# A change to a kernel

A Trainium2 kernel in raw Bass for eight cores. Each change is traced through the code before it is run; then its result is given, and at the end why.

## The inputs

From the reference program:

~~~python
D_MODEL = 1024
BATCH = 1
SEQ = 1024
DEPTH = 2
DEC_BATCH = 1
DEC_SEQ = 64
PAST_LEN = 2048
CHUNK = 64
D_MIX = D_MODEL
ATTN_WIDTH = D_MIX // 2
RET_WIDTH = D_MIX - ATTN_WIDTH
N_HEADS = 8
HEAD_DIM = ATTN_WIDTH // N_HEADS
N_KV_HEADS = 2
KV_GROUP = N_HEADS // N_KV_HEADS
KV_WIDTH = N_KV_HEADS * HEAD_DIM
IDX_HEADS = 8
IDX_DIM = 64
TOPK_MAX = 256
Q_BLOCK = 128
RET_HEADS = 4
RET_DK = RET_WIDTH // RET_HEADS
RET_DV = RET_WIDTH // RET_HEADS
PLE_DIM = 256
RMS_EPS = 1e-6
NEG_INF = -1e30
ATTN_SCALE = HEAD_DIM ** -0.5
IDX_SCALE = IDX_DIM ** -0.5
IDX_HEAD_SCALE = IDX_HEADS ** -0.5
ROPE_BASE = 10000.0
SPLIT_SIZES = (ATTN_WIDTH, KV_WIDTH, KV_WIDTH, ATTN_WIDTH,
               IDX_HEADS * IDX_DIM, IDX_DIM, IDX_HEADS,
               RET_HEADS * RET_DK, RET_HEADS * RET_DK, RET_HEADS * RET_DV, RET_WIDTH)
D_IN = sum(SPLIT_SIZES)
kernel_name = "hybrid_dsa_retention_stream_step"
_drawn_inputs = setup_inputs
def setup_inputs(seed: int = 0) -> dict:
    key = jax.random.key(seed)
    ks = jax.random.split(key, 20)
    f32 = jnp.float32
    nrm = lambda k, shape, s: jax.random.normal(k, shape, f32) * s
    return {
        "x_prompt": nrm(ks[0], (BATCH, SEQ, D_MODEL), 1.0),
        "x_sample": nrm(ks[1], (DEC_BATCH, DEC_SEQ, D_MODEL), 1.0),
        "cache_k": nrm(ks[2], (DEPTH, DEC_BATCH, PAST_LEN, N_KV_HEADS, HEAD_DIM), 1.0),
        "cache_v": nrm(ks[3], (DEPTH, DEC_BATCH, PAST_LEN, N_KV_HEADS, HEAD_DIM), 1.0),
        "cache_k_idx": nrm(ks[4], (DEPTH, DEC_BATCH, PAST_LEN, IDX_DIM), 1.0),
        "state_ret": nrm(ks[5], (DEPTH, DEC_BATCH, RET_HEADS, RET_DK, RET_DV), 0.5),
        "p_prompt": nrm(ks[6], (DEPTH, BATCH, SEQ, PLE_DIM), 1.0),
        "p_sample": nrm(ks[7], (DEPTH, DEC_BATCH, DEC_SEQ, PLE_DIM), 1.0),
        "w_in": nrm(ks[8], (DEPTH, D_MODEL, D_IN), D_MODEL ** -0.5),
        "w_out": nrm(ks[9], (DEPTH, D_MIX, D_MODEL), D_MIX ** -0.5),
        "norm_g": 1.0 + nrm(ks[10], (DEPTH, D_MODEL), 0.05),
        "q_norm_g": 1.0 + nrm(ks[11], (DEPTH, HEAD_DIM), 0.05),
        "k_norm_g": 1.0 + nrm(ks[12], (DEPTH, HEAD_DIM), 0.05),
        "ret_norm_g": 1.0 + nrm(ks[13], (DEPTH, RET_WIDTH), 0.05),
        "ple_proj": nrm(ks[14], (DEPTH, PLE_DIM, D_MODEL), PLE_DIM ** -0.5),
        "ple_gate": nrm(ks[15], (DEPTH, D_MODEL, D_MODEL), D_MODEL ** -0.5),
        "ple_norm_g": 1.0 + nrm(ks[16], (DEPTH, D_MODEL), 0.05),
    }
def setup_inputs(seed=0):
    import zlib
    import numpy as np
    out = dict(_drawn_inputs(seed))
    spreads = {}
    factors = {'q_norm_g': 8.0, 'ple_norm_g': 4.689}
    for name, (base, spread) in spreads.items():
        noise = np.random.default_rng([zlib.crc32(name.encode()), seed]).standard_normal(out[name].shape)
        drawn = base * np.exp(spread * noise) if base else spread * noise
        out[name] = __import__('jax').numpy.asarray(drawn.astype(out[name].dtype))
    for name, factor in factors.items():
        out[name] = (out[name] * factor).astype(out[name].dtype)
    return out
~~~

## The kernel

This version passes the check below. Parts that the changes do not touch are left out, as marked.

~~~python
from contextlib import ExitStack
import concourse.bass as bass
from concourse import mybir
D = 1024
SEQ, DEC, PAST = 1024, 64, 2048
DEPTH = 2
HEADS, KV, HD = 8, 2, 64
IH = 8
RH, RD = 4, 128
PLE = 256
TOPK = 256
CHUNK = 64
EPS = 1e-6
P = 128
SAMPLE = SEQ // P
TILES = SAMPLE + 1
KT = D // P
# ... lines 18 to 20 left out
H_SCALE, W_SCALE = 16.0, 64.0
# ... lines 22 to 26 left out
AQ, AK, AG, IQ, IK = 0, 512, 768, 1280, 1792
RQ, RK, RV, RG = 1864, 2376, 2888, 3400
KVI = 2 * KV * HD + HD + IH
# ... lines 30 to 34 left out
ROLES = [
# ... lines 36 to 52 left out
        self.filled, self.freed, self.n, self.ap = filled, freed, n, ap
class Ring:
    def __init__(self, aps, sems):
        self.aps, self.sems, self.count = aps, sems, 0
    def next(self):
        i, n = self.count % len(self.aps), self.count // len(self.aps)
        self.count += 1
        return Use(self.sems[i][0], self.sems[i][1], n, self.aps[i])
def heads(ap, n, w):
    return ap.rearrange("p (h d) -> p h d", h=n, d=w)
def build(nc, I, O):
    role = nc.values_load(I["role"][0:1, 0:1], min_val=0, max_val=CORES - 1,
                          skip_runtime_bounds_check_because="the host gives each core its number")
    with ExitStack() as shared:
# ... lines 67 to 71 left out
        PS = shared.enter_context(nc.psum_tensor("PS", [P, 8 * 512], mybir.dt.float32))
# ... lines 73 to 87 left out
        def roles(n):
            core, tiles, own = ROLES[n]
# ... lines 90 to 97 left out
def program(nc, I, O, core, tiles, own_last, PS, lasting, sets, spills):
# ... lines 99 to 101 left out
    bank = [PS[:, 512 * i:512 * i + 512] for i in range(8)]
# ... lines 103 to 105 left out
        def landed(layer, j, n=None):
# ... lines 107 to 110 left out
    n_all = len(tiles)
# ... lines 112 to 115 left out
    def y_landed(layer, j, n=None):
# ... lines 117 to 121 left out
    SCORE_AT, at = {}, 0
# ... lines 123 to 129 left out
    with ExitStack() as ctx:
# ... lines 131 to 135 left out
        SC = sb("SC", [P, max(SCORES, 2 * P + KT * KVI)])
        KIT = sb("KIT", [P, 2 * (PAST + DEC) if sampled else 3 * SEQ])
# ... lines 138 to 143 left out
        U = sb("U", [P, 13312])
# ... lines 145 to 152 left out
        ST = sb("ST", [P, RH, RD])
        wi = sb("wi", [P, n_all, IH])
        wi_pair = sb("wi_pair", [P, IH // 2])
        st = sb("st", [P, 160])
# ... lines 157 to 162 left out
        half = sb("half", [P, 16])
# ... lines 164 to 191 left out
        def weight(layer, c):
            slot = (SLOT_OF_SAMPLE if sampled else SLOT_OF)[layer + c // CHUNKS][c % CHUNKS]
            if slot is None:
                late = SC[:, 2 * P:2 * P + KT * KVI].bitcast(f16)
                return late.rearrange("p (x k n) -> p x k n", x=2, k=KT)
# ... lines 197 to 209 stand in the diff
                stage = staging[n % len(staging)]
                if c == "V":
# ... lines 212 to 231 left out
            def load(sp, n):
                c, k = pieces[n]
                stage, _, _, _ = parts(n)
                if n >= len(staging):
                    before = n - len(staging)
                    name, count = split_to(before + 1)[pool_has(before)]
                    sp.wait_ge(S(name), count)
# ... lines 239 to 247 left out
                sp.dma_start(stage, src).then_inc(s_stage[n % len(staging)], 16)
            def high(act, n):
                stage, hi, _, gain = parts(n)
                act.wait_ge(s_stage[n % len(staging)], 16 * (n // len(staging) + 1))
                nc.scalar.activation(hi, stage, ACT.Copy, scale=gain).then_inc(S("whi"), 1)
            def low(dve, n):
# ... lines 254 to 258 left out
            def low_pool(pool, n):
                if not pool_has(n):
                    return
# ... lines 262 to 268 stand in the diff
            return place[t] * P
        def projection(layer, b, t, c, r, ks=range(KT)):
            w, here, slot = KVI if c == 0 else 512, slice(column(t), column(t) + r), weight(layer, c)
            for k in ks:
                for x, y in ((0, 0), (0, 1), (1, 0)):
                    last = nc.tensor.matmul(b.ap[0:r, 0:w], H16[:, x, k, here], slot[:, y, k, 0:w],
                                            start=k == 0 and x + y == 0, stop=k == KT - 1 and x == 1)
            return last
# ... lines 277 to 286 left out
        def hidden_low(dve, b, t, k0, scale, n, r, apart=False):
            dve.wait_ge(S("hhi"), n + 1)
            for x, y, src in of_bank(b, r, apart):
                last = nc.vector.scalar_tensor_tensor(H16[:, 1, k0 + x:k0 + y, column(t):column(t) + r], src, scale,
                                                      H16[:, 0, k0 + x:k0 + y, column(t):column(t) + r], ALU.mult, ALU.subtract)
            last.then_inc(b.freed, 1)
# ... lines 293 to 303 left out
        for layer in range(DEPTH):
            run_layer = (layer, tiles if layer == 0 else own_last)
            own = run_layer[1]
# ... lines 307 to 314 left out
            solo = gated and n_own == 1
# ... lines 316 to 323 left out
            if not gated:
                S, ring_sems, s_stage = use_set(0)
                Hs = scratch([1024] * 6 + [512] * 4 + [KVI] * 3 + [P] * 7 + [2 * P] * 3)
                HS, HN, JUNK = Hs[0:3], Hs[3:5], Hs[5]
                KVS, KN, KI2, KSQ, KD = Hs[10:13], Hs[13:16], Hs[16:19], Hs[19], Hs[20:23]
                first_pieces = KT if layer == 0 else 0
                load_piece, high, low, low_pool, split_to, n_pieces = splitter(layer, loads[0], Hs[6:10] + [U[:, 12288:12800]],
                                                                           shared_from=None if n_all == 1 else first_pieces)
# ... lines 332 to 337 left out
                rA, rT = Ring(bank[0:2], ring_sems[0:2]), Ring(bank[2:5], ring_sems[2:5])
# ... lines 339 to 360 left out
                with nc.Block() as block:
                    @block.sync
                    def _(sp):
# ... lines 364 to 375 left out
                        first = share(0)[:5]
# ... lines 377 to 418 left out
                                    hidden_high(act, use["T", i, j], tiles[i], 4 * j, H_SCALE, P)
# ... lines 420 to 511 left out
                                    hidden_low(dve, use["T", i, j], tiles[i], 4 * j, H_SCALE, 2 * i + j, P)
# ... lines 513 to 608 left out
            else:
                S, ring_sems, s_stage = use_set(0)
                Hs = scratch([1024] * 7 + [P] * 4 + [512] * 3 + [KVI] * 3 + [40] + [P] * 3 + [2 * P] * 3)
                HS, HN, TH, JUNK = Hs[0:3], Hs[3:5], Hs[5], Hs[6]
                KN, KSQ, stages = Hs[7:10], Hs[10], Hs[11:14] + [U[:, 12288 + 512 * j:12800 + 512 * j] for j in range(2)]
# ... lines 614 to 616 left out
                load_piece, high, low, low_pool, split_to, n_pieces = splitter(layer, loads[0], stages, shared_from=0)
# ... lines 618 to 625 left out
                rA, rT, rG = Ring(bank[1:2], ring_sems[1:2]), Ring(bank[2:5], ring_sems[2:5]), Ring(bank[5:8], ring_sems[5:8])
# ... lines 627 to 643 left out
                with nc.Block() as block:
# ... lines 645 to 729 left out
                    def _(pool):
                        for s in range(n_all + 2):
                            if s >= 2:
# ... lines 733 to 741 left out
                                nc.gpsimd.tensor_scalar(wi[:, gate_order[u]], src[:, 2 * P + HD:KVI], IH ** -0.5, 0.0, ALU.mult, ALU.add).then_inc(S("vki"), 1)
                                pool.wait_ge(S("ksq"), 2 * u + 2)
                                k2 = KSS[:, 2 * u:2 * u + 2]
                                nc.gpsimd.tensor_scalar(k2, k2, 1.0 / HD, EPS, ALU.mult, ALU.add).then_inc(S("krs"), 1)
                                pool.wait_ge(S("krs"), 2 * u + 1)
                                nc.gpsimd.tensor_tensor(KRS[:, 2 * u:2 * u + 2], k2, half[:, 0:2], ALU.pow).then_inc(S("krs"), 1)
                            if s < n_all:
                                pool.wait_ge(S("ss"), s + 1)
                                nc.gpsimd.tensor_scalar(SS[:, s:s + 1], SS[:, s:s + 1], 1.0 / D, EPS, ALU.mult, ALU.add).then_inc(S("pchain"), 1)
                                pool.wait_ge(S("pchain"), s + 1)
                                nc.gpsimd.tensor_tensor(RS[:, s:s + 1], SS[:, s:s + 1], half[:, 0:1], ALU.pow).then_inc(S("rs"), 1)
# ... lines 753 to 755 left out
                    def _(dve):
                        def gated_half(s, j):
# ... lines 758 to 761 left out
                            nc.vector.scalar_tensor_tensor(TH[:, x], TH[:, x], 1.0, PG[s % 2][:, x], ALU.add, ALU.mult).then_inc(S("gth"), 1)
                            dve.wait_ge(S("gth"), 2 * s + j + 1)
# ... lines 764 to 770 stand in the diff
                                dve.wait_ge(S("khi"), u + 1)
                                nc.vector.scalar_tensor_tensor(KI16[1][:, c0:c0 + P], b.ap[:, P:2 * P], I_SCALE, KI16[0][:, c0:c0 + P], ALU.mult, ALU.subtract)
# ... lines 773 to 775 left out
                            if 2 <= s <= n_all + 1:
# ... lines 777 to 796 left out
                                for x in range(2):
                                    last = nc.vector.tensor_copy(KD[u % 3].rearrange("p (g x d) -> p g x d", g=2, x=2)[:, :, x], kn)
# ... lines 799 to 807 stand in the diff
                                if s >= 2:
                                    b = use["T", s - 2, 1]
                                    dve.wait_ge(b.filled, b.n + 1)
                                nc.vector.tensor_scalar(HN[s % 2], HS[s % 3], RS[:, s:s + 1], None, ALU.mult).then_inc(S("hn"), 1)
# ... lines 812 to 814 left out
                    def _(pe):
                        def gate(s, j):
# ... lines 817 to 819 left out
                            projection(0, b, at(s), 10 + j, P).then_inc(b.filled, 1)
# ... lines 821 to 830 left out
                        def keys_and_values(u):
# ... lines 832 to 835 left out
                            if u == 0:
                                for split, count in split_to(KT):
                                    pe.wait_ge(S(split), count)
                            if b.n:
                                pe.wait_ge(b.freed, b.n)
                            projection(layer, b, at(u), 0, P).then_inc(b.filled, 1)
# ... lines 842 to 851 left out
                        for s in range(n_all + 1):
# ... lines 853 to 858 left out
                            elif s:
                                b = first_use(1, 0)
                                projection(layer, b, searched[0], 1, P).then_inc(b.filled, 1)
                            if s >= 1:
# ... lines 863 to 868 stand in the diff
            PREFIX = KIT[:, LMAX // 2:LMAX].bitcast(f16)
            SIGNS = KIT[:, LMAX // 2:LMAX].bitcast(bf16)
# ... lines 871 to 881 left out
            def count_signs(act, first, last, source):
                for n in range(first, last):
# ... lines 884 to 888 left out
                    nc.scalar.activation(SIGNS[:, 0:length(t)], source(k), ACT.Sign, bias=bound(k),
                                         accum_out=tally(k)).then_inc(S("tally"), 1)
# ... lines 891 to 898 left out
            def search_ranks(dve):
                s = S("sc")
                for j, t in enumerate(searched):
                    if j:
                        dve.wait_ge(s, j)
                    nc.vector.tensor_scalar(MARKS[:, 0:length(t)], tile_scores(j), 0.0, -float(TOPK), ALU.is_ge, ALU.add,
                                            accum_out=lost[:, j:j + 1]).then_inc(s, 1)
# ... lines 906 to 959 left out
            def selection(dve, t, marks, prefix, n, k):
# ... lines 961 to 970 left out
                elif k == 1:
                    nc.vector.tensor_scalar(marks, z, th, -float(TOPK), ALU.is_gt, ALU.add, accum_out=lost[:, j:j + 1]).then_inc(s, 1)
# ... lines 973 to 984 left out
            if solo:
                t, last_tile = own[0], n_all - 1
                B, sems_b, _ = use_set(1)
                S, sems_c, s_stage = use_set(2)
                X, T2, XR = U[:, 0:1024], U[:, 1024:2048], [U[:, 2048:3072], U[:, 3072:4096]]
                RVB, RGB, QRT, KRT, INB = [U[:, 4096:4608], U[:, 4608:5120]], U[:, 5120:5632], U[:, 5632:6144], U[:, 6144:6656], U[:, 6656:7168]
                REL = [U[:, 5120:6144], U[:, 6144:7168]]
                M1, AT, QT, GT, TANH = (U[:, at:at + 512] for at in (7168, 7680, 8192, 8704, 9216))
                IQB, IQT, QT = AT.bitcast(f16), GT.bitcast(f16), QT.bitcast(f16)
                PIN, PIN16 = U[:, 9728:9984], U[:, 9984:10240].bitcast(f16).rearrange("p (x n) -> p x n", x=2)
                stages = [U[:, 10624 + 512 * j:11136 + 512 * j] for j in range(5)]
                ident16 = U[:, 13184:13248].bitcast(f16)
                SQ, QF, QN = SC[:, 0:512], SC[:, 512:1024], SC[:, 1024:1536].bitcast(f16)
# ... lines 998 to 1004 stand in the diff
                score = SC[:, SCORE_AT[t]:SCORE_AT[t] + L]
                key_groups = [range(a, min(a + 4, n_all)) for a in range(0, n_all, 4)]
                n_groups = len(key_groups)
                logits = lambda h: KIT[:, SEQ * (h % 3):SEQ * (h % 3) + L]
                def parts_of_query(x):
                    where = lambda g: QN.rearrange("r (h x d) -> r h x d", h=HEADS, x=2)[:, 4 * g:4 * g + 4, x ^ g]
# ... lines 1011 to 1017 stand in the diff
                    ready_at[c] = len(piece_of)
                chunk_of = {"aq": 2, "ag": 3, "rq": 4, "rg": 7, "gate0": 10, "gate1": 11}
                chunk_of.update({f"rk{i}": 5 for i in range(n_all)})
                chunk_of.update({f"rv{i}": 6 for i in range(n_all)})
                slot_user = {7: "aq", 8: "ag", 9: "rq", 10: f"rk{last_tile}", 11: f"rv{last_tile}"}
                order = []
                rounds_done, pieces_done = 0, 0
                def rounds_to(n):
                    nonlocal rounds_done
                    while rounds_done < min(n, BITS):
# ... lines 1028 to 1031 left out
                        if rounds_done == BITS:
                            order.append(("FOUND",))
                def pieces_to(n):
                    nonlocal pieces_done
# ... lines 1036 to 1048 stand in the diff
                atoms, following = [], {}
                def after(n, *steps):
# ... lines 1051 to 1060 stand in the diff
                        atoms[-1].append(("DEC", i))
                    elif name[:2] == "rv":
                        atoms[-1].append(("RVC", i))
                        if i < last_tile:
# ... lines 1065 to 1074 left out
                    elif name == "rq":
                        atoms[-1].append(("DEC", "q"))
                        after(4, ("TQ",))
                        after(5, ("TQC",))
# ... lines 1079 to 1093 stand in the diff
                    nonlocal used_atoms
                    if used_atoms < len(atoms):
# ... lines 1096 to 1104 stand in the diff
                    if used_atoms > SEARCHED:
                        k = SELECT * (used_atoms - SEARCHED - 1) // (CHOSEN - SEARCHED)
                        order += [("SEL", x) for x in range(k, SELECT * (used_atoms - SEARCHED) // (CHOSEN - SEARCHED))]
                for h in range(3):
                    order.append(("QK", h))
# ... lines 1110 to 1118 stand in the diff
                            order.extend(late)
                            late.clear()
                        order.append(("P", e, k))
                        ahead += 1
                        if k == n_groups - 1 and e + 3 < HEADS:
                            order.append(("QK", e + 3))
                            late.append(("EXP", e + 3))
# ... lines 1126 to 1150 stand in the diff
                    elif kind == "REL":
                        use[what] = rR.next()
                    elif kind == "QK":
                        use[what] = rQ.next()
                    elif kind in ("U", "INNER", "O"):
                        use[what] = rU.next()
                    elif kind == "DEC":
                        decays[what[1]] = len(decays)
                use["o"] = rO.next()
                nth_group = {pair: m for m, pair in enumerate(pairs)}
                rel_scale = HD ** -0.5 / I_SCALE ** 2
                rotated = lambda i: 5 * (decays[i] + 1)
                with nc.Block() as block:
                    @block.sync
                    def _(sp):
# ... lines 1166 to 1172 left out
                        for what in order:
                            if what[0] == "W" and what[1] + 5 < n_pieces:
                                load_piece(sp, what[1] + 5)
                            elif what[0] == "XIN":
                                sp.wait_ge(B("rot"), 5 * (n_all + 1))
                                sp.dma_start(HR, y_tile(t)).then_inc(S("h_in0"), 16)
                            elif what == ("ST", last_tile):
                                sp.wait_ge(B("state"), n_all + 1)
                                sp.dma_start(O["new_state_ret_prompt"][layer, 0].rearrange("h d e -> d h e"), ST[:]).then_inc(s_state_out, 16)
                            elif what[0] == "GATED":
                                x = slice(512 * what[1], 512 * what[1] + 512)
                                sp.wait_ge(S("gp"), what[1] + 1)
                                sp.dma_start(y_tile(t)[:, x], HR[:, x]).then_inc(y_landed(layer, what[1])[0], 16)
# ... lines 1186 to 1189 left out
                    def _(act):
# ... lines 1191 to 1199 left out
                        for what in order:
# ... lines 1201 to 1230 left out
                            elif kind == "ROUND":
# ... lines 1232 to 1238 left out
                                nc.scalar.activation(SIGNS[:, 0:L], word_halves(t, 1) if n < HIGH_BITS else score, ACT.Sign, bias=bound(0),
                                                     accum_out=tally(0)).then_inc(B("tally"), 1)
# ... lines 1241 to 1260 left out
                            elif kind == "TQC":
                                act.wait_ge(B("scored"), IH)
# ... lines 1263 to 1265 left out
                            elif kind == "OSQ":
                                w = use["O",]
                                act.wait_ge(w.filled, w.n + 1)
                                nc.scalar.activation(M1, w.ap, ACT.Square).then_inc(B("sq"), 1)
                            elif kind == "MTRC":
                                hidden_high(act, use["MTR",], t, 4, RETAINED, P)
# ... lines 1272 to 1279 stand in the diff
                            elif kind == "EXP":
                                h = what[1]
                                act.wait_ge(S("max"), h + 1)
                                nc.scalar.activation(logits(h), logits(h), ACT.Exp, bias=NM[:, h % 4:h % 4 + 1], accum_out=DEN[:, h:h + 1]).then_inc(S("prob"), 1)
                            elif kind == "P":
                                m, w = nth_group[what[1:]], len(key_groups[what[2]]) * P
                                act.wait_ge(b.filled, b.n + 1)
                                if m >= 3:
                                    act.wait_ge(S("used"), m - 2)
# ... lines 1289 to 1300 stand in the diff
                                x = 512 * what[1]
                                act.wait_ge(b.filled, b.n + 1)
                                nc.scalar.activation(TH[:, x:x + 512], b.ap, ACT.Tanh, scale=0.5 * UNIT).then_inc(b.freed, 1)
                    @block.gpsimd
                    def _(pool):
# ... lines 1306 to 1317 left out
                        for what in order:
# ... lines 1319 to 1329 left out
                            elif kind == "QSS":
                                pool.wait_ge(S("qss"), 1)
                                nc.gpsimd.tensor_scalar(QSS, QSS, 1.0 / HD, EPS / UNIT ** 2, ALU.mult, ALU.add).then_inc(S("qrs"), 1)
                                pool.wait_ge(S("qrs"), 1)
                                nc.gpsimd.tensor_tensor(QRS, QSS, half[:, 0:8], ALU.pow).then_inc(S("qrs"), 1)
                            elif kind == "MSS":
                                pool.wait_ge(B("mss"), 1)
                                nc.gpsimd.tensor_scalar(MSS, MSS, 1.0 / RD, EPS, ALU.mult, ALU.add).then_inc(B("mrs"), 1)
                                pool.wait_ge(B("mrs"), 1)
# ... lines 1339 to 1347 stand in the diff
                        nc.vector.tensor_copy(ident16, ident[:]).then_inc(B("both"), 1)
                        nc.vector.memset(ST[:], 0.0).then_inc(B("state"), 1)
                        nth_hidden = {"MTRC": 0, "MTC": 1, "TC": 2}
                        for what in order:
# ... lines 1352 to 1354 left out
                            elif kind == "IQ":
                                w = use["iq"]
                                dve.wait_ge(B("qhi"), 1)
                                nc.vector.scalar_tensor_tensor(index_part(1), heads(w.ap, IH, HD), UNIT * I_SCALE, index_part(0), ALU.mult, ALU.subtract).then_inc(w.freed, 1)
                            elif kind == "QSS":
                                dve.wait_ge(S("sq"), 1)
                                nc.vector.tensor_reduce(QSS, heads(SQ, 8, HD), AX.X, ALU.add).then_inc(S("qss"), 1)
                            elif kind == "QF":
                                w = use["aq"]
                                dve.wait_ge(S("qrs"), 2)
                                nc.vector.tensor_tensor(heads(QF, HEADS, HD), heads(w.ap, HEADS, HD), QRS.unsqueeze(2).to_broadcast([P, HEADS, HD]), ALU.mult).then_inc(w.freed, 1)
# ... lines 1366 to 1453 left out
                            elif kind == "QK":
# ... lines 1455 to 1460 left out
                                nc.vector.tensor_tensor_reduce(out=logits(h), in0=b.ap[:, 0:L], in1=score, scale=HD ** -0.5 / (Q_SCALE * K_SCALE), scalar=-3e38,
                                                               op0=ALU.add, op1=ALU.max, accum_out=mx).then_inc(b.freed, 1)
                                dve.wait_ge(b.freed, b.n + 1)
                                nc.vector.tensor_scalar(NM[:, h % 4:h % 4 + 1], mx, -1.0, None, ALU.mult).then_inc(S("max"), 1)
# ... lines 1465 to 1468 left out
                            elif kind == "MIX":
                                w = use["o"]
                                dve.wait_ge(S("prob"), HEADS)
                                nc.vector.reciprocal(RDEN, DEN).then_inc(S("rden"), 1)
                                dve.wait_ge(S("rden"), 1)
                                dve.wait_ge(S("used"), len(pairs))
                                nc.vector.tensor_tensor(heads(AT, 8, HD), heads(w.ap, 8, HD), RDEN.unsqueeze(2).to_broadcast([P, 8, HD]), ALU.mult).then_inc(w.freed, 1)
# ... lines 1476 to 1479 left out
                            elif kind == "ADD":
                                x = slice(512 * what[1], 512 * what[1] + 512)
                                w = use["OUT", what[1]]
                                if what[1] == 0:
                                    dve.wait_ge(S("h_in0"), 16)
# ... lines 1485 to 1492 stand in the diff
                                j = what[1]
                                x = slice(512 * j, 512 * j + 512)
                                w, v = use["GATE", j], use["PP", j]
                                dve.wait_ge(v.freed, v.n + 1)
                                dve.wait_ge(w.freed, w.n + 1)
                                nc.vector.scalar_tensor_tensor(TH[:, x], TH[:, x], 1.0, PP[:, x], ALU.add, ALU.mult).then_inc(S("gth"), 1)
                                dve.wait_ge(S("gth"), j + 1)
                                nc.vector.scalar_tensor_tensor(HR[:, x], TH[:, x], 0.5, HR[:, x], ALU.mult, ALU.add).then_inc(S("gp"), 1)
                    @block.tensor
                    def _(pe):
# ... lines 1503 to 1505 left out
                        def weights_of(c):
                            if c in ready_at:
                                for split, count in split_to(ready_at[c]):
                                    pe.wait_ge(S(split), count)
# ... lines 1510 to 1527 left out
                        for what in order:
# ... lines 1529 to 1594 left out
                            elif kind == "MTR":
                                pe.wait_ge(B("m1"), 1)
                                transposed(b, M1, ident[:])
                            elif kind == "PP":
# ... lines 1599 to 1604 stand in the diff
                                        last = nc.tensor.matmul(b.ap, PIN16[:, p, k * P:k * P + P], WP16[:, w, k, x:x + 512],
                                                                start=k + p + w == 0, stop=k == 1 and p == 1)
# ... lines 1607 to 1637 left out
                            elif kind == "V":
# ... lines 1639 to 1641 left out
                                for j, kt in enumerate(key_groups[n]):
                                    for x, y in ((0, 0), (0, 1), (1, 0)):
                                        last = nc.tensor.matmul(o.ap[:, h * HD:h * HD + HD], PT[m % 3][:, 512 * x + j * P:512 * x + j * P + P],
                                                                V16[:, kt, y, HD * (h // 4):HD * (h // 4) + HD],
                                                                start=kt == 0 and x + y == 0, stop=x == 1 and kt == last_tile)
                                last.then_inc(S("used"), 1)
                            elif kind == "MT":
# ... lines 1649 to 1655 stand in the diff
                                    for j in range(2):
                                        w = use["T", j]
                                        pe.wait_ge(w.freed, w.n + 1)
# ... lines 1659 to 1667 left out
            load_piece, high, low, low_pool, split_to, n_pieces = splitter(layer, loads[1], Q2[7:11])
            IQB, IQT, REL = [q.bitcast(f16) for q in Q2[0:2]], [q.bitcast(f16) for q in [Q2[11]] + Q2[2:4]], Q2[4:7]
# ... lines 1670 to 1676 left out
            rA, rT = Ring(bank[0:1], ring_sems[0:1]), Ring(bank[1:2], ring_sems[1:2])
            rS = Ring([PS[:, 1024 * j:1024 * j + 1024] for j in range(1, 4)], ring_sems[2:5])
# ... lines 1679 to 1842 left out
            load_piece, high, low, low_pool, split_to, n_pieces = splitter(layer, loads[2], Q3[4:8])
            SQ, TH, QF = Q3[0], Q3[1], Q3[8]
            TOP = U[:, 10240:12288]
            QT, GT = [TOP[:, 512 * j:512 * j + 512].bitcast(f16) for j in range(2)], [TOP[:, 512 * j:512 * j + 512] for j in range(2, 4)]
            QN, QTS = [q.bitcast(f16) for q in Q3[2:4]], QT[0]
# ... lines 1848 to 1856 left out
            QSS, QRS = st[:, 0:16], st[:, 16:32]
            rA, rT, _ = rings()
# ... lines 1859 to 2029 left out
            RVB, RGB, QRT, KRT, INB, M1 = Q4[4:6], Q4[6:8], Q4[8], Q4[9], Q4[10], Q4[11]
            SQ = M1
            TH = Q4[15]
            load_piece, high, low, low_pool, split_to, n_pieces = splitter(layer, loads[3], Q4[12:15])
            later = lambda i: range(n_pieces * i // n_all, n_pieces * (i + 1) // n_all) if i < n_all else ()
            MSS, MRS = st[:, 0:4], st[:, 4:8]
# ... lines 2036 to 2038 left out
            rA, rT, _ = rings()
# ... lines 2040 to 2069 left out
            with nc.Block() as block:
# ... lines 2071 to 2086 left out
                def _(act):
                    low_half = lambda k: tile_scores(NV + k)
                    def count(i, slot):
# ... lines 2090 to 2132 left out
                            hidden_high(act, use["MT", u], tiles[u], 4, 0.5 * UNIT * H_SCALE, rows(tiles[u]))
# ... lines 2134 to 2243 left out
                            hidden_low(dve, use["MT", u], tiles[u], 4, 0.5 * UNIT * H_SCALE, nth_own[u], rows(tiles[u]))
# ... lines 2245 to 2321 left out
            PT, AT = [q.bitcast(f16) for q in Q5[0:3]], Q5[3]
            G = GT
            HR, HN, TH, PIN = Q5[4:6], Q5[6], Q5[7], Q5[8]
            PIN16 = Q5[9].bitcast(f16).rearrange("p (x n) -> p x n", x=2)
            marks5, prefix5 = Q5[10].bitcast(bf16), Q5[11].bitcast(f16)
            PP = Q5[15]
            load_piece, high, low, low_pool, split_to, n_pieces = splitter(layer, loads[4], Q5[12:15] + [U[:, 12288 + 512 * j:12800 + 512 * j] for j in range(2)], shared_from=0, every=1 if deferred else 2)
# ... lines 2329 to 2332 left out
            _, rT, rS = rings()
# ... lines 2334 to 2363 left out
            order, late, made = [], [], []
# ... lines 2365 to 2626 left out
                            nc.gpsimd.tensor_scalar(NSS[0:r, u:u + 1], NSS[0:r, u:u + 1], 1.0 / D, EPS, ALU.mult, ALU.add).then_inc(S("nrs"), 1)
                            pool.wait_ge(S("nrs"), 2 * u + 1)
                            nc.gpsimd.tensor_tensor(NRS[0:r, u:u + 1], NSS[0:r, u:u + 1], half[0:r, 0:1], ALU.pow).then_inc(S("nrs"), 1)
# ... lines 2630 to 2637 left out
                            w = use["P", last, len(groups(ORDER[work[last][0]])) - 1]
# ... lines 2639 to 2697 left out
                            nc.vector.tensor_scalar(HN[0:r], hr, NRS[0:r, u:u + 1], None, ALU.mult).then_inc(S("nhn"), 1)
# ... lines 2699 to 2849 left out
    half = RD // 2
# ... lines 2851 to 2913 left out
~~~

## The check

Each version is built for the chip and then run in the instruction-level simulator with its race detector on. The run must end, and the outputs must be finite and agree with the reference within bounds. A version can fail by a data race, a semaphore race, a deadlock, NaN or inf, wrong values, a read of memory that it has not written, or a refusal by the build. The simulator fills memory that was never written with NaN and refuses most reads of bytes that still belong to an earlier tile.

## Change 1, to the kernel above

~~~diff
--- before.py
+++ after.py
@@ -197,13 +197,15 @@
             return W16[:, :, slot]
         def first_use(which, i):
             return Use(sets[which][f"filled{i}"], sets[which][f"freed{i}"], 0, bank[i])
-        def splitter(layer, chunks, staging, shared_from=None, every=2):
+        def splitter(layer, chunks, staging, shared_from=None, every=2, all_from=None):
             pieces = [(c, k) for c in chunks for k in range(PAST // 512 if c in ("V", "K", "I", "PLE") else KT)]
             shared_from = len(pieces) if shared_from is None else shared_from
             def pool_has(n):
-                return n >= shared_from and (n - shared_from) % every == 0
+                return n >= shared_from and (n - shared_from) % every == 0 or all_from is not None and n >= all_from
+            def of_pool_to(n):
+                return sum(pool_has(k) for k in range(n))
             def split_to(n):
-                of_pool = (max(n - shared_from, 0) + every - 1) // every
+                of_pool = of_pool_to(n)
                 return [("wlo", n - of_pool), ("wlo_pool", of_pool)] if of_pool else [("wlo", n)]
             def parts(n):
                 c, k = pieces[n]
@@ -262,7 +264,7 @@
                 stage, hi, lo, gain = parts(n)
                 pool.wait_ge(S("whi"), n + 1)
                 nc.gpsimd.tensor_scalar(stage, stage, gain, 0.0, ALU.mult, ALU.add).then_inc(S("wscaled"), 1)
-                pool.wait_ge(S("wscaled"), (n - shared_from) // every + 1)
+                pool.wait_ge(S("wscaled"), of_pool_to(n) + 1)
                 nc.gpsimd.tensor_tensor(lo, stage, hi, ALU.subtract).then_inc(S("wlo_pool"), 1)
             return load, high, low, low_pool, split_to, len(pieces)
         def column(t):
@@ -764,7 +766,12 @@
                             nc.vector.scalar_tensor_tensor(HS[s % 3][:, x], TH[:, x], 0.5, HS[s % 3][:, x], ALU.mult, ALU.add).then_inc(S("gp"), 1)
                         for j in range(2):
                             dve.wait_ge(*y_landed(0, j))
+                        def halves_of(u):
+                            for j in range(2):
+                                hidden_low(dve, use["T", u, j], at(u), 4 * j, H_SCALE, 2 * u + j, P)
                         for s in range(n_all + 3):
+                            if s == n_all:
+                                halves_of(s - 1)
                             if s >= 3:
                                 u = s - 3
                                 b, c0 = use["kT", u], gate_order[u] * P
@@ -799,9 +806,8 @@
                                 last.then_inc(S("twice"), 1)
                             if s < n_all:
                                 gated_half(s, 0)
-                            if 1 <= s <= n_all:
-                                for j in range(2):
-                                    hidden_low(dve, use["T", s - 1, j], at(s - 1), 4 * j, H_SCALE, 2 * (s - 1) + j, P)
+                            if 1 <= s < n_all:
+                                halves_of(s - 1)
                             if s < n_all:
                                 gated_half(s, 1)
                                 dve.wait_ge(S("rs"), s + 1)
@@ -863,6 +869,12 @@
                                 keys_and_values(s - 1)
                             if s >= 2:
                                 keys(s - 2)
+                        if solo:
+                            w, b = use["kvi", n_all - 1], first_use(1, 1)
+                            pe.wait_ge(w.freed, w.n + 1)
+                            for split, count in split_to(n_pieces):
+                                pe.wait_ge(S(split), count)
+                            projection(layer, b, own[0], 2, P).then_inc(b.filled, 1)
                         keys(n_all - 1)
             LMAX = max(length(t) for t in searched)
             MARKS = KIT[:, 0:LMAX // 2].bitcast(bf16)
@@ -998,7 +1010,7 @@
                 PT = [SC[:, 512 * j:512 * j + 512].bitcast(f16) for j in range(3)]
                 HR, PP, HN, TH = X, T2, XR[0], XR[1]
                 QSS, QRS, MSS, MRS = st[:, 66:74], st[:, 74:82], st[:, 82:86], st[:, 86:90]
-                DEN, RDEN, MX, NM, NSS, NRS = st[:, 0:8], st[:, 16:24], st[:, 32:36], st[:, 44:48], st[:, 48:49], st[:, 57:58]
+                DEN, RDEN, MX, NM, NSS, NRS = st[:, 0:8], st[:, 16:24], st[:, 32:36], st[:, 44:48], st[:, 48:50], st[:, 57:58]
                 MIXED = 0.5 * UNIT * H_SCALE / (P_SCALE * V_SCALE)
                 RETAINED = 0.5 * UNIT * H_SCALE
                 L = length(t)
@@ -1011,7 +1023,7 @@
                     return [(where(g), heads(QF, HEADS, HD)[:, 4 * g:4 * g + 4]) for g in range(KV)]
                 index_part = lambda x: IQB.rearrange("p (h x d) -> p h x d", h=IH, x=2)[:, :, x]
                 later_loads = [3, 4, 7, 8, "PLE", 9, 10, 11]
-                load_piece, high, low, low_pool, split_to, n_pieces = splitter(layer, later_loads, stages, shared_from=0, every=2)
+                load_piece, high, low, low_pool, split_to, n_pieces = splitter(layer, later_loads, stages, shared_from=0, every=2, all_from=6 * KT - 4)
                 piece_of, ready_at = [], {}
                 for c in later_loads:
                     piece_of += [c] * (4 if c == "PLE" else KT)
@@ -1036,13 +1048,13 @@
                     while pieces_done < min(n, n_pieces):
                         order.append(("W", pieces_done))
                         pieces_done += 1
-                order += [("PJ", "aq", q) for q in range(4)]
-                order += [("IQ",), ("IQT",), ("IQC",), ("QSQ",), ("QSS",)]
-                beside = {1: [("QF",)], 2: [("QHI",)], 3: [("QLO",)], 4: [("DEC", 0), ("QT",)], 5: [("QTC",)]}
+                order += [("IQ",), ("PJ", "rk0", 0), ("PJ", "rk0", 1), ("IQT",), ("IQC",), ("QSQ",), ("QSS",)]
+                first = [("rk0", 2), ("rk0", 3)] + [("rv0", q) for q in range(4)] + [("rk1", 0), ("rk1", 1)]
+                beside = {1: [("QF",)], 2: [("QHI",), ("DEC", 0)], 3: [("QLO",)], 4: [("QT",)], 5: [("QTC",), ("RVC", 0)]}
                 for h in range(IH):
-                    order += [("REL", h), ("PJ", "rk0" if h < 4 else "rv0", h % 4)] + beside.get(h, [])
+                    order += [("REL", h), ("PJ", *first[h])] + beside.get(h, [])
                     pieces_to(h)
-                order += [("RVC", 0), ("EDGE",), ("RANKS",), ("SIGNS",)]
+                order += [("EDGE",), ("RANKS",), ("SIGNS",)]
                 names = []
                 for i in range(1, n_all):
                     names += [f"rk{i}", f"rv{i}"] + {1: ["ag"], 2: ["rq"], last_tile: ["rg"]}.get(i, [])
@@ -1051,10 +1063,10 @@
                     following.setdefault(len(atoms) - 1 + n, []).extend(steps)
                 def atom(*steps):
                     atoms.append(list(steps) + following.pop(len(atoms), []))
-                following[1] = [("U", 0)]
-                following[2] = [("ST", 0)]
+                following[0] = [("U", 0)]
+                following[1] = [("ST", 0)]
                 for name in names:
-                    for q in range(4):
+                    for q in range(2 if name == "rk1" else 0, 4):
                         atom(("PJ", name, q))
                     i = int(name[2:] or 0)
                     if name[:2] == "rk":
@@ -1079,15 +1091,15 @@
                     elif name == "rg":
                         atoms[-1].append(("RGT",))
                         after(1, ("RGM",))
-                atom(("O",), ("OSQ",), ("MSS",), ("PP", 0))
-                atom(("PP", 1), ("M1",))
-                atom(("U", last_tile))
-                atom(("MTR",), ("MTRC",), ("ST", last_tile))
+                atom(("O",), ("OSQ",), ("MSS",))
+                atom(("M1",), ("U", last_tile))
+                atom(("ST", last_tile), ("MTR",), ("MTRC",))
                 for e in range(2):
                     for j in range(2):
                         atom(("OUT", j, e))
                 assert not following
-                SEARCHED, CHOSEN = len(atoms) * 52 // 76, len(atoms) * 57 // 76
+                KEPT = 3
+                SEARCHED, CHOSEN = len(atoms) * 50 // 73, len(atoms) * 58 // 73
                 OWN_DONE = max(CHOSEN, next(n for n, steps in enumerate(atoms) if ("PJ", f"rv{last_tile}", 3) in steps) + 1)
                 used_atoms = 0
                 def next_atom():
@@ -1096,9 +1108,9 @@
                         order.extend(atoms[used_atoms])
                         used_atoms += 1
                         if used_atoms <= CHOSEN:
-                            pieces_to(IH + (ready_at["PLE"] - IH) * used_atoms // CHOSEN)
+                            pieces_to(IH + (ready_at[9] - IH) * used_atoms // CHOSEN)
                         elif used_atoms > OWN_DONE:
-                            pieces_to(ready_at["PLE"] + (n_pieces - ready_at["PLE"]) * (used_atoms - OWN_DONE) // (len(atoms) - OWN_DONE))
+                            pieces_to(ready_at[9] + (n_pieces - ready_at[9]) * (used_atoms - OWN_DONE) // (len(atoms) - KEPT - OWN_DONE))
                 while used_atoms < CHOSEN:
                     next_atom()
                     rounds_to(BITS * used_atoms // SEARCHED)
@@ -1110,9 +1122,11 @@
                     next_atom()
                     order.append(("EXP", h))
                 pairs = [(h, n) for h in range(HEADS) for n in range(n_groups)]
-                left = len(atoms) - used_atoms - 2
+                left = len(atoms) - used_atoms - KEPT
                 ahead, late = 0, []
                 for m, (h, n) in enumerate(pairs):
+                    order.extend(late)
+                    late.clear()
                     while ahead < min(m + 3, len(pairs)):
                         e, k = pairs[ahead]
                         if ("EXP", e) in late:
@@ -1126,25 +1140,28 @@
                     order.append(("V", h, n))
                     for _ in range(left * (m + 1) // len(pairs) - left * m // len(pairs)):
                         next_atom()
-                    if len(late) > 1:
-                        order.append(late.pop(0))
+                pieces_to(n_pieces)
                 order += [("MIX",)]
-                while used_atoms < len(atoms):
+                while used_atoms < len(atoms) - 1:
                     next_atom()
-                pieces_to(n_pieces)
-                order += [("MT",), ("MTC",)]
-                order += [("OUT", 0, 2), ("OUT", 0, 3), ("ADD", 0), ("OUT", 1, 2), ("OUT", 1, 3), ("ADD", 1), ("NORM",)]
-                order += [("T", 0), ("TC", 0), ("T", 1), ("TC", 1)]
+                order += [("MT",)]
+                next_atom()
+                order += [("MTC",)]
+                order += [("OUT", 0, 2), ("OUT", 0, 3), ("ADD", 0), ("SQUARE", 0), ("OUT", 1, 2), ("OUT", 1, 3), ("ADD", 1), ("SQUARE", 1), ("NORM",)]
+                order += [("PP", 0), ("PP", 1), ("T", 0), ("TC", 0), ("T", 1), ("TC", 1), ("PPC", 0), ("PPC", 1)]
                 order += [("GATE", 0), ("GATED", 0), ("GATE", 1), ("GATED", 1)]
                 rA, rT = Ring(bank[0:2], sems_b[0:2]), Ring(bank[2:4], sems_b[2:4])
                 rR = Ring([PS[:, 2048:3072], PS[:, 3072:4096]], sems_b[4:6])
                 rQ, rO, rU = Ring([PS[:, 2048:3072]], sems_c[4:5]), Ring(bank[6:7], sems_c[6:7]), Ring(bank[7:8], sems_c[7:8])
-                use, decays = {"iq": rA.next()}, {}
+                rP = Ring(bank[6:7], sems_c[5:6])
+                use, decays = {"iq": rA.next(), "aq": rA.next()}, {}
                 for what in order:
                     kind = what[0]
                     if kind == "PJ" and what[2] == 0:
-                        use[what[1]] = rA.next()
-                    elif kind in ("OUT", "GATE", "PP") and what[2:] in ((), (0,)):
+                        use[what[1]] = (rT if what[1] == "rk0" else rA).next()
+                    elif kind == "PP":
+                        use[what] = (rU, rP)[what[1]].next()
+                    elif kind in ("OUT", "GATE") and what[2:] in ((), (0,)):
                         use[what[:2]] = rA.next()
                     elif kind in ("IQT", "QT", "TQ", "TK", "P", "MTR", "MT", "T"):
                         use[what] = rT.next()
@@ -1272,8 +1289,9 @@
                             elif kind == "PIN":
                                 act.wait_ge(S("p_in"), 16)
                                 nc.scalar.activation(PIN16[:, 0], PIN, ACT.Copy, scale=H_SCALE).then_inc(S("part_hi"), 1)
-                            elif kind == "PP":
+                            elif kind == "PPC":
                                 x = 512 * what[1]
+                                b = use["PP", what[1]]
                                 act.wait_ge(b.filled, b.n + 1)
                                 act.wait_ge(B("rot"), 5 * (n_all + 1))
                                 nc.scalar.activation(PP[:, x:x + 512], b.ap, ACT.Copy, scale=UNIT).then_inc(b.freed, 1)
@@ -1289,12 +1307,14 @@
                                 nc.scalar.activation(PT[m % 3][:, 0:w], b.ap[:, 0:w], ACT.Copy, scale=P_SCALE).then_inc(S("phi"), 1)
                             elif kind == "MTC":
                                 hidden_high(act, use["MT",], t, 0, MIXED, P)
-                            elif kind == "NORM":
-                                w = use["OUT", 1]
+                            elif kind == "SQUARE":
+                                j = what[1]
+                                x = slice(512 * j, 512 * j + 512)
+                                w = use["OUT", j]
                                 act.wait_ge(w.freed, w.n + 1)
                                 w = use["U", last_tile]
                                 act.wait_ge(w.filled, w.n + 1)
-                                nc.scalar.activation(TH, HR, ACT.Square, accum_out=NSS).then_inc(S("nss"), 1)
+                                nc.scalar.activation(TH[:, x], HR[:, x], ACT.Square, accum_out=NSS[:, j:j + 1]).then_inc(S("nss"), 1)
                             elif kind == "TC":
                                 hidden_high(act, use["T", what[1]], t, 4 * what[1], H_SCALE, P)
                             elif kind == "GATE":
@@ -1339,9 +1359,12 @@
                                 nc.gpsimd.tensor_tensor(MRS, MSS, half[:, 0:4], ALU.pow).then_inc(B("mrs"), 1)
                             elif kind == "NORM":
                                 pool.wait_ge(S("nss"), 1)
-                                nc.gpsimd.tensor_scalar(NSS, NSS, 1.0 / D, EPS, ALU.mult, ALU.add).then_inc(S("nrs"), 1)
+                                nc.gpsimd.tensor_scalar(NSS[:, 0:1], NSS[:, 0:1], 1.0 / D, EPS, ALU.mult, ALU.add).then_inc(S("nrs"), 1)
+                                pool.wait_ge(S("nss"), 2)
                                 pool.wait_ge(S("nrs"), 1)
-                                nc.gpsimd.tensor_tensor(NRS, NSS, half[:, 0:1], ALU.pow).then_inc(S("nrs"), 1)
+                                nc.gpsimd.tensor_scalar(NSS[:, 1:2], NSS[:, 1:2], 1.0 / D, NSS[:, 0:1], ALU.mult, ALU.add).then_inc(S("nrs"), 1)
+                                pool.wait_ge(S("nrs"), 2)
+                                nc.gpsimd.tensor_tensor(NRS, NSS[:, 1:2], half[:, 0:1], ALU.pow).then_inc(S("nrs"), 1)
                     @block.vector
                     def _(dve):
                         state = ST[:].rearrange("p h e -> p (h e)")
@@ -1485,8 +1508,10 @@
                                 dve.wait_ge(w.filled, w.n + 1)
                                 nc.vector.scalar_tensor_tensor(HR[:, x], w.ap, UNIT, HR[:, x], ALU.mult, ALU.add).then_inc(w.freed, 1)
                             elif kind == "NORM":
-                                dve.wait_ge(S("nrs"), 2)
-                                nc.vector.tensor_scalar(HN, HR, NRS, None, ALU.mult).then_inc(S("nhn"), 1)
+                                dve.wait_ge(S("nrs"), 3)
+                                for j in range(2):
+                                    x = slice(512 * j, 512 * j + 512)
+                                    nc.vector.tensor_scalar(HN[:, x], HR[:, x], NRS, None, ALU.mult).then_inc(S("nhn"), 1)
                             elif kind == "TC":
                                 hidden_low(dve, use["T", what[1]], t, 4 * what[1], H_SCALE, 2 + what[1], P)
                             elif kind == "GATED":
@@ -1599,6 +1624,9 @@
                                 weights_of("PLE")
                                 pe.wait_ge(S("part_lo"), 2)
                                 free(b)
+                                if what[1]:
+                                    w = use["o"]
+                                    pe.wait_ge(w.freed, w.n + 1)
                                 x = 512 * what[1]
                                 for k in range(2):
                                     for p, w in ((0, 0), (0, 1), (1, 0)):
@@ -1649,7 +1677,7 @@
                                 pe.wait_ge(S("mix"), 1)
                                 transposed(b, AT, ident[:])
                             elif kind == "T":
-                                pe.wait_ge(S("nhn"), 1)
+                                pe.wait_ge(S("nhn"), what[1] + 1)
                                 transposed(b, HN[:, 512 * what[1]:512 * what[1] + 512], ident[:])
                             elif kind == "GATE":
                                 if what[1] == 0:
~~~

### Trace

1. Hunks in order.
 - `splitter` gains `all_from`, `of_pool_to`; the counts of `wlo`, `wlo_pool`, `wscaled` change form.
 - Gated block, vector: `halves_of(u)`; the last tile's `hidden_low` moves from after the step's kT and kvi work to the top of step `s == n_all`.
 - Gated block, tensor: for `solo`, an added `projection(layer, b, own[0], 2, P)` into `first_use(1, 1)`, bank 1, set 1.
 - Solo: `NSS` widens to `st[:, 48:50]`; `all_from=6 * KT - 4` = 44.
 - Order: `aq` projection removed; half of `rk0` before `IQT`, from ring rT; its other half, `rv0`, half of `rk1` inside REL.
 - Atoms: `following` shifts, PP leaves the atoms, `KEPT = 3`, thresholds, `ready_at[9]`.
 - P/V loop: `late` flushed at loop head. Tail: MT, SQUARE, PP, PPC.
 - Rings: `rP` on bank 6 with `sems_c[5:6]`; `use["aq"]` preset; `rk0` on rT.
 - Act PPC, SQUARE; pool NORM in three ops; vector NORM in two; tensor PP wait, T wait.

2. Splitter counts. Old: n=5, shared_from 0, every 2: pool pieces 0,2,4 give 3; `of_pool_to(5)` gives 3. The old wait `(n - shared_from)//every + 1` for n=4 is 3; new `of_pool_to(4)+1` = 2+1 = 3. Agreed. For n=45 with all_from 44: pieces 0..44 even are 23 (0,2,..,44); `of_pool_to(45)` = 23, wait 24; it is the 24th pool piece. `wlo` for n=46: 46-24 = 22, odd pieces 1..43, 22. Consistent. Precedence: `A and B or C and D` parses as meant. `low` on the vector (lines 254 to 258 unseen) presumably skips on `pool_has(n)`; load already uses `split_to(before + 1)[pool_has(before)]`. For before=0: split_to(1) is [("wlo",0),("wlo_pool",1)], index 1. For before=45: [("wlo",22),("wlo_pool",24)]. Closes. Can low's in-line count involve `every`? The lines are left out.

3. Pieces: chunks 3,4,7,8 give 32, PLE 4 gives 36, then 9,10,11 give 60. `all_from`=44 is ready_at[9]. pieces_to runs to ready_at[9] by CHOSEN, then 60 by len(atoms)-3. `ready_at[9]` exists as 9 is in later_loads. W 36..43 (chunk 9) enter slots whose users were projected earlier: `slot_user` 9 is `rq`, 10 `rk last`, 11 `rv last`; lines 239 to 247 and slot maps are unseen. slot_user 9: "rq": keys could be slots or chunks. Chunk 9 pieces 36..43 now get written before CHOSEN. Does the `hi` writer wait for the slot's old user? `slot_user` is used somewhere in left-out lines, with `order.index`-like or act waits on `use[...].filled`. If chunk 9 waits for `rq`'s fill, rq must precede W 36 in order on the tensor queue.

4. Is that ordering kept? n_all is SEQ tiles for the core; solo has one own tile. Names: rk1, rv1, ag, rk2, rv2, rq, ... With n_all = 8, atoms: rk 7*4-2 = 26, rv 28, ag, rq, rg 12, total 66; tail: 1+1+1+4 = 7; total 73. This matches `* 50 // 73` for the core with n_all = 8. Before: 68 + 8 = 76, matching 76. CHOSEN = 58, SEARCHED = 50. rq's atoms: rk1 2, rv1 4, ag 4, rk2 4, rv2 4 → 18, rq at 18..21. W 36 issues when 8+36*u//58 >= 37, so u >= 47. rq's finished by atom 22. Closed for 9. Chunk 10's user `rk7`: names index: after rq 22, rk3..rk6, rv3..rv6 8*4 = 32 → 54, rk7 54..57, rv7 58..61, rg 62..65. OWN_DONE = max(58, 62) = 62. Chunk 10 pieces 44+ issue only for used_atoms > 62: after rv7. Closed. Between 58 and 62 no W. Good.

5. Weight loads prefetch: `("W", n)` triggers load n+5; n up to 59. Pieces all emitted: at used=70 (73-3): 44+16*8//8 = 60; at 71 min with n_pieces. `pieces_to(n_pieces)` follows the pair loop. GATE's weights ready after. Load of piece 41+5: waits split of piece 41, issued in order. Chunks 7 and 8 slots: 8 is `ag`, 7 is `aq`; `slot_user = {7: "aq", 8: "ag"...}`. `use["aq"]` remains defined, so a wait on its filled works.

6. Preset uses: `rA = Ring(bank[0:2], sems_b[0:2])`; iq is bank 0 count 0, aq bank 1 count 0. `first_use(1,1)` is set 1 `filled1`/`freed1`, n 0, bank 1. If `sems_b` is in order filled_i/freed_i, identical. The old `use["aq"]` was also the second rA use, as the first PJ. Same bank and n. Closed: same slot, only issued earlier.

7. Early aq projection in the gated block. Bank 1 there is `rA = Ring(bank[1:2], ...)`, set 0: used by kvi, whose last use is `use["kvi", n_all-1]`; the tensor waits `w.freed, w.n + 1`. Does gate/kvi share rA? kvi `free` matched `b.freed`. rA single bank 1; kvi for u=7 is the last kvi issued (keys_and_values(s-1) at s=8 precedes). Is kvi's freed incremented once per use, after all reads? The pool reads `src` = KVS copy in SBUF (pool cannot reach PSUM), so the copy frees it. Is that freed posted without needing keys(n_all-1), issued after on the tensor? The copy waits for kvi filled, and for nothing that needs keys(n_all-1). No cycle: keys(7) follows on the tensor, and the vector/pool stages s=8,9,10 for u=7 need freed work independent of keys(7) until kT.

8. H16 for own[0]: column(own[0]) must be written by hidden_low. own[0] is presumably the last tile; kvi for u=7 already waited for hidden low and high of `at(7)`; all tiles are then complete, whichever order. Weight chunk 2: `weight(layer,2)`, `split_to(n_pieces)` of the gated splitter, waiting all pieces' splits. Deadlock question: do any of the loads[0] pieces get loaded into a slot awaiting a tensor op after this point? Loads and highs issue over steps s; chunk 2's slot must be in loads[0]; formerly the solo block's aq projection had `weights_of("aq")` with ready_at lacking c=2 → no wait because the earlier block ended. So chunk 2 is loaded by then. All pieces complete in this block. Does the last piece depend on `keys(7)`? The vector's low for remaining pieces may be placed at step s=10, after the vector waits `kT` 7 (step s = n_all+2 = 10, u=7). kT 7 is filled by keys(7), issued on tensor after the new wait. The low pieces' vector placement lies in lines 812 to 814, left out; shares of `n_all` or n_all+3 steps are unseen.

9. Examination of what is visible: the pool loop is `range(n_all + 2)`; it has no wait on kT in what is printed. The vector loop is n_all + 3 with the kT wait at head of s≥3; lows scheduled at step s=10 after that wait would hang. Sync's `first = share(0)[:5]` belongs to the non-gated block, where shares are by step. The tensor's loop runs `n_all + 1` steps; `elif s: first_use(1,0) projection(layer, b, searched[0], 1, P)` stands at s = n_all. It lies ahead of kT 7. Nothing printed shows lows after the last kT wait. Remains a residual.

10. hidden_low move at s == n_all. Semaphore order on `T` frees: at step 8 on the vector, T 7 halves now before kT work for u=5 and KD of u=6. Waits: `hhi` 16, from act's hidden_high, which needs T 7 filled, needing `hn` 8, from vector step 7. Act order: might act for step 8 do something that waits on vector step 8's kT (khi → act writes hi for kT 5) before hidden_high 7? Act's khi at kT 5 needs tensor's keys(5), issued at s=7 on tensor, before T? In tensor step: T(s-?) unseen, keys_and_values(s-1), keys(s-2). At tensor s=8, kvi(7) then keys(6), so kT 5 came in s=7. keys(5) needs KD (`twice` 6), from vector step at u = s-2 → s=7. So nothing in act before hidden_high 7 needs vector step 8's later part unless act at step 8 handles kvi 7 etc. T ring: T and kT share rT banks 2..4 perhaps; T 7 fills need a freed bank of an earlier use: uses in order. With rT of 3 banks, T 7,0 / T 7,1 could need kT 5's or kT 4's bank freed, kT 5 being freed by the vector at step 8 (u = 5), now after halves_of(7). That is the deadlock question. Order of uses: T(s,0), T(s,1), then kT; tensor emits T(s-1,*) at step s, then kvi(s-1), then keys(s-2). Sequence: T6,0 T6,1 kT5 T7,0 T7,1 kT6 kT7. With three banks in this order: T7,0 reuses T6,0's bank, T7,1 reuses T6,1's bank, kT6 reuses kT5's. So T 7 does not need kT 5 freed. Closed, on the order the printed tensor lines imply (`keys_and_values(s - 1)` then `keys(s - 2)`).

11. `rk0` on rT: rT in solo is bank[2:4], sems_b[2:4]. Kind PJ q==0 → next. use rk0 = bank 2 n0, IQT = bank 3 n0 (order IQ, PJ rk0 0, 1, IQT), QT bank 2 n1, after `("PJ","rk0",3)` at REL 1 and DEC 0 at h=2, QT at 4 waits rk0 freed. DEC 0 is the releaser in the vector, ahead of QT. Closed. rv0: rA third use, bank 0 n1, waits iq freed (vector IQ first). rk1: bank 1 n1, needs aq freed: QF at h=1, before rk1 at h=6. Closed. Act QSQ waits aq filled, done. REL banks 4..7, separate.

12. DEC order and `rotated(i) = 5*(decays+1)` follows order. Before, DEC 0 at h=4 with RVC 0 at end; now RVC after QTC. U 0 in atom 0's following: `following[0]` popped at atom 0, which is ("PJ","rk1",2). U 0 needs rotated keys and RVC 0, issued in the REL phase; no cycle. KRT/QRT/INB alias REL buffers: REL = U[5120:6144], U[6144:7168]; RGB 5120, QRT 5632, KRT 6144, INB 6656. DEC 0 writes which? RVB is at 4096. DEC writes rotated output KRT (6144) perhaps while REL buffer 1 is still live. Previously DEC 0 was at h=4, also in the REL span, so its writes cannot be plain KRT without REL conflict; X, T2, XR at 0..4096 are its work area. U 0 uses XR as state input; RVB[0] holds RVC. RVC 0 at h=5 writes RVB[0], 4096, unaliased by REL. Closed.

13. DEC/ST step: ST waits unchanged; `U` ring rU: bank 7, which REL occupied (3072:4096). U 0 in atom 0 comes after all RELs; its release wait against REL lies in unseen lines, formerly two atoms later. QK/rR are ordered by an unseen wait.

14. End: PP 0 on rU bank 7, n after U last and others; PP 1 on rP bank 6 with `sems_c[5:6]`: fresh n=0. Bank 6's old user is `o`, and tensor PP waits `w.freed` of MIX. Kinds using rU: U, INNER, O; U last is released by ST last. PPC frees it: `b.freed` inc by act. SQUARE waits U last filled (TH aliases XR[1], an operand of U): tensor's U last read complete; `HN` = XR[0] too, vector NORM after nss. PPC writes PP=T2 after rot. GATED waits `v.freed, v.n+1`. Closed. Is `b = use.get(what)` for PP stage on tensor: use[what]=("PP",j). Good.

15. NORM chain: pool `nss` 1, op `nrs` 1; nss 2; wait nrs 1; tensor_scalar with pointer scalar NSS[:,0:1] fp32 and immediate; nrs 2; pow; nrs 3. Value: s1/D + (s0/D+EPS). `accum_out` overwrite of NSS columns 48, 49: column 49 free? st 44:48 is NM, 57 NRS; others 66+. bounds may sit there but those are set elsewhere; st has 160 columns. tally, bound views (lines 871 to 881) unseen. `nss` two increments by act in order. SQUARE 0 waits OUT 0 freed by ADD 0. Act order: SQUARE 0 before OUT 1, fine. SQUARE 1 writes TH upper half; GATE tanh writes TH on the same engine.

16. T waits `nhn` j+1; HN first-half done. ADD: HR input h_in0. Hidden columns H16 written by TC after the last OUT read: hidden_high waits T filled, tensor order puts OUT before. MTRC/MTC unaffected; `nth_hidden` gives hhi 1.. order MTRC, MTC, TC: preserved. MTRC transposes: atom order ST, MTR; tensor MTR needs `m1`. M1 in vector precedes U last's ST; fine. OUT e=0/1 parts in atoms 3..6; KEPT = 3 leaves OUT(0,1), OUT(1,0), OUT(1,1). In the loop left=73-used-3; OUT(0,0) runs inside, needing rA bank freed, hidden 4.. from MTRC, and weights 8, whose pieces 24..31 done. Closed. Last atom after MT lets OUT(1,1) fill the wait; MTC on act is independent.

17. `late` flush: late EXP h must precede P; QK e+3 uses logits h%3, after P e last k transposed. EXP late emitted next iteration before more P's; existing `extend(late)` guards remain. QK's vector op precedes EXP. rQ single, order preserved. Closed.

18. Weighing: semaphores, rings and counts all close on the printed lines. The riskiest new access is the bank 1 projection in the gated block, closed by `pe.wait_ge(w.freed, w.n + 1)`, with the residual of the `split_to(n_pieces)` wait ahead of `keys(n_all - 1)`. The forecast is a pass, with a hang the likeliest failure.

Verdict before the run: it passes the check (chance of passing: 70 in 100).

### Result

The version passed the check. It also gave the right result on a Trainium2 chip.

## Why change 1 passed

A near version deadlocked:

~~~text
DeadlockException: Deadlock detected!
simulate(): machine quiescent with 7 timeline(s) still parked — deadlock:
  Core 0: ACT waits for PE, PE waits for PL, PL waits for ACT.
  The program has branches, so an instruction said to be still to come may never run.
  Core 0: ACT is stuck at I-11812 (EventSemaphore, just before kernel.py:1297): c_filled6 (Sem207) is 1 and must be >= 2. PE I-21965 (Matmult, kernel.py:276) would add 1, but comes 3596 instructions after I-13634, where PE is stuck; 17 more instructions would add to it.
[cut]
~~~

From that version to this one:

~~~diff
--- before.py
+++ after.py
@@ -1154,4 +1154,5 @@
                 rR = Ring([PS[:, 2048:3072], PS[:, 3072:4096]], sems_b[4:6])
                 rQ, rO, rU = Ring([PS[:, 2048:3072]], sems_c[4:5]), Ring(bank[6:7], sems_c[6:7]), Ring(bank[7:8], sems_c[7:8])
+                rP = Ring(bank[6:7], sems_c[5:6])
                 use, decays = {"iq": rA.next(), "aq": rA.next()}, {}
                 for what in order:
@@ -1160,7 +1161,5 @@
                         use[what[1]] = (rT if what[1] == "rk0" else rA).next()
                     elif kind == "PP":
-                        use[what] = (rU, rO)[what[1]].next()
-                    elif kind == "MIX":
-                        use["o"] = rO.next()
+                        use[what] = (rU, rP)[what[1]].next()
                     elif kind in ("OUT", "GATE") and what[2:] in ((), (0,)):
                         use[what[:2]] = rA.next()
@@ -1175,4 +1174,5 @@
                     elif kind == "DEC":
                         decays[what[1]] = len(decays)
+                use["o"] = rO.next()
                 nth_group = {pair: m for m, pair in enumerate(pairs)}
                 rel_scale = HD ** -0.5 / I_SCALE ** 2
@@ -1625,4 +1625,7 @@
                                 pe.wait_ge(S("part_lo"), 2)
                                 free(b)
+                                if what[1]:
+                                    w = use["o"]
+                                    pe.wait_ge(w.freed, w.n + 1)
                                 x = 512 * what[1]
                                 for k in range(2):
~~~

The place most easily broken is bank 6, which passes from the attention output `o` to `PP` 1. The rule comes from the code: a ring use waits for `b.filled` to reach `b.n + 1`, so every earlier use of that semaphore must have raised it once. `o` does not. Its matmuls end in `last.then_inc(S("used"), 1)`; of its pair only the freed count is raised, by `MIX` through `w.freed`.

The near version drew `o` and then `PP` 1 from `rO`, so `PP` 1 had n = 1 and `PPC` 1 waited for 2. `PP` 1 itself could supply only the first count. The message fits: `c_filled6` is 1 and must be >= 2, just before the `PPC` activation. The PE instructions said to be still to come are later ones; the PE and Pool links of the cycle are likely consequences of the parked ACT.

Here `rP = Ring(bank[6:7], sems_c[5:6])` gives `PP` 1 its own pair with n = 0, so one fill satisfies ACT. That drops the ring's freed wait on `o`, and `w = use["o"]` with `pe.wait_ge(w.freed, w.n + 1)` puts it back, so the overwrite of bank 6 follows `MIX`'s read. `PP` 0 can share `rU`, where `SQUARE`'s `w.filled` wait shows that `U` does raise filled.

The trace in hindsight. The forecast was right. Step 14 decided it: "fresh n=0", with the tensor wait on `o`'s freed count. It closed the bank reuse but never noted that `V` increments `used` and not `o`'s filled, which the near version needed.

Step 13 is false: "formerly two atoms later". `U` 0 moved from `following[1]` to `following[0]`, one atom index. Step 15's "others 66+" is false too: the changed line puts `DEN`, `RDEN` and `MX` at `st[:, 0:8]`, `st[:, 16:24]` and `st[:, 32:36]`, though none of them covers column 49.

The pass settles for this run the open doubts of steps 8 and 9 (the `split_to(n_pieces)` wait before `keys(n_all - 1)`), step 10's order of the T and kT uses, and step 15's column 49. Steps 3, 8, 9, 10, 12, 13 and 15 rested partly on left-out lines or a guess. Step 18 named the bank 1 projection, not bank 6, as the riskiest place.

To carry over. When a PSUM bank gains a second user on an existing ring, check that the first user raises the ring's filled count as well as its freed count; if a separate semaphore pair is used instead, check that the freed order is restored, here by an explicit wait.
